# A change to a kernel

A Trainium2 kernel in raw Bass. Each change is traced through the code before it is run; then its result is given, and at the end why.

## The inputs

From the reference program:

~~~python
D_MODEL = 1024
BATCH = 1
SEQ = 256
DEPTH = 4
N_MIXERS = 3
N_A = (DEPTH + 2) // 3
N_B = (DEPTH + 1) // 3
N_C = DEPTH // 3
N_HEADS = 16
HEAD_DIM = D_MODEL // N_HEADS
D_FF = ((8 * D_MODEL // 3 + 127) // 128) * 128
ROPE_THETA = 500000.0
ROT_DIM = HEAD_DIM // 4
Q_BLOCK = 128
EPS = 1e-6
NEG = -1e30
MOBA_BLOCK = 256
MOBA_TOPK = 3
MOBA_Q_CHUNK = 32
MLA_Q_RANK = 384
MLA_KV_RANK = 256
MLA_NOPE = 64
MLA_ROPE = 32
MLA_V = 64
MLA_IN = MLA_Q_RANK + MLA_KV_RANK + MLA_ROPE
DEPTH_2 = 2
H_A = 4
DH_A = 64
W_A = H_A * 2 * DH_A
ROPE_THETA_2 = 10000.0
H_B = 8
N_B_2 = 64
W_B = H_B * N_B_2
R_W = 64
R_A = 64
R_G = 160
RWKV_LN_EPS = 64e-5
H_C = 4
DK_C = 128
DV_C = 128
W_C = H_C * DK_C
HGRN_CHUNK = 32
D_FF_2 = 2816
N_MOD = 9
P_A = 3 * W_A
P_B = 3 * W_B + R_W + R_A + R_G
P_C = 4 * W_C
P_G = 3 * D_MODEL
P_TOTAL = P_A + P_B + P_C + P_G
_drawn_inputs = setup_inputs
def setup_inputs(seed=0):
    out = dict(first_inputs(seed))
    for name, value in second_inputs(seed + 1).items():
        if name != "x":
            out[name + "_2"] = value
    return out
def setup_inputs(seed=0):
    import zlib
    import numpy as np
    out = dict(_drawn_inputs(seed))
    spreads = {}
    factors = {'norm_ffn1': 3.247,
     'norm_ffn2': 3.848,
     'mla_q_norm': 8.0,
     'mla_kv_norm': 8.0,
     'final_norm': 2.759,
     'norm_w_2': 6.021,
     'qk_norm_w_2': 22.105,
     'lambda_qk_2': 5.908,
     'subln_w_2': 200.0,
     'rwkv_w2_2': 4.087,
     'rwkv_a0_2': 8.0,
     'rwkv_k_k_2': 200.0,
     'rwkv_k_a_2': 4.399,
     'rwkv_ln_w_2': 200.0,
     'rwkv_ln_b_2': 200.0,
     'hgrn_lower_bounds_2': 8.0,
     'hgrn_norm_w_2': 37.126}
    for name, (base, spread) in spreads.items():
        noise = np.random.default_rng([zlib.crc32(name.encode()), seed]).standard_normal(out[name].shape)
        drawn = base * np.exp(spread * noise) if base else spread * noise
        out[name] = __import__('jax').numpy.asarray(drawn.astype(out[name].dtype))
    for name, factor in factors.items():
        out[name] = (out[name] * factor).astype(out[name].dtype)
    return out
~~~

## The kernel

This version passes the check below. Parts that the changes do not touch are left out, as marked.

~~~python
import math
from contextlib import ExitStack
import numpy as np
import concourse.bass as bass
from concourse import mybir
F32 = mybir.dt.float32
F32R = mybir.dt.float32r
I32 = mybir.dt.int32
ALU = mybir.AluOpType
ACT = mybir.ActivationFunctionType
AX = mybir.AxisListType
P = 128
D = 1024
KC = D // P
SEQ = 256
NT = SEQ // P
# ... lines 17 to 25 left out
N_PAIRS = N_HEADS // 2
# ... lines 27 to 33 left out
H_A, DH_A = 4, 64
W_A = H_A * 2 * DH_A
H_B, N_B = 8, 64
W_B = H_B * N_B
# ... lines 38 to 44 left out
BC = W_B // P
BLK = 64
LEVELS = [1, 2, 4, 8, 16, 32, 64]
# ... lines 48 to 62 left out
class Step:
    def __init__(self, s, j=None):
        self.s, self.j = s, j
    def n(self, per=1, add=0):
        fixed = per * self.s + add
        return fixed if self.j is None else fixed + self.j * (2 * per)
    def half(self, per, add=0):
        fixed = per * (self.s // 2) + add
        return fixed if self.j is None else fixed + self.j * per
    def plus(self, k):
        return Step(self.s + k, self.j)
    @property
    def odd(self):
        return self.s % 2
class Events:
    def __init__(self, sem, *names):
        self.sem, self.first, self.order = sem, {}, []
        for name, times in names:
            self.first[name] = len(self.order) + 1
            self.order += [name] * times
        self.raised = 0
    def at(self, layer, name, k=0):
        return self.sem, layer * len(self.order) + self.first[name] + k
    def next(self, name):
        assert self.order[self.raised % len(self.order)] == name, (name, self.raised)
        self.raised += 1
        return self.sem, 1
class Counts:
    def __init__(self):
        self.load = 0
        self.ffn = 0
        self.even = 0
        self.odd = 0
# ... lines 96 to 103 left out
        self.sb = 0
        self.lin = 0
# ... lines 106 to 113 left out
        self.first = 0
        self.rows = 0
        self.entries = 0
        self.split = 0
    def dmas(self, w, per):
        first = self.first + (self.first + w.s) % 2
# ... lines 120 to 124 left out
        self.load = self.first = self.first + loads
# ... lines 126 to 134 left out
def program(nc, A, out):
    ctx = ExitStack()
    with ctx:
        def sb(name, shape, dt=F32):
            return ctx.enter_context(nc.sbuf_tensor(name, shape, dt))
        def sem(name):
            return ctx.enter_context(nc.semaphore(name))
        bank = [ctx.enter_context(nc.psum_tensor(f"bank{i}", [P, 512], F32)) for i in range(8)]
        proj_ps = bank[0:2]
        turn_ps = bank[2]
        down_ps = bank[3:7]
        aux_ps = bank[7]
# ... lines 147 to 149 left out
        wproj = [sb_whole(f"wproj{i}", [P, KC * 512]) for i in range(2)]
        wdown = [sb_whole(f"wdown{i}", [P, 2, D]) for i in range(2)]
        xT = sb_whole("xT", [P, KC, SEQ])
# ... lines 153 to 196 left out
        def view(*shape):
            size = int(np.prod(shape))
            at, place[0] = place[0], place[0] + size
            assert place[0] <= ARENA, place[0]
            flat = arena[:, at:at + size]
            names = "abcd"[:len(shape)]
            return flat if len(shape) == 1 else flat.rearrange(
                f"p ({' '.join(names)}) -> p {' '.join(names)}", **dict(zip(names, shape)))
# ... lines 205 to 207 left out
        ident = sb("ident", [P, P])
# ... lines 209 to 266 left out
            return pair_x_hi_parts[c // BC][:, c % BC, :]
        def pair_half(half):
            return slice(half * PAIR_COLS // 2, (half + 1) * PAIR_COLS // 2)
# ... lines 270 to 275 stand in the diff
        mod_acc += [modrow[:].rearrange("p a n -> p (a n)")[:, 2 * D + b * 256:2 * D + (b + 1) * 256]
                    for b in range(MOD_TILES - len(mod_acc))]
# ... lines 278 to 282 left out
        causal_rev = view(NT, SEQ)
        pastneg = view(NT, SEQ)
        grow = view(D)
# ... lines 286 to 291 left out
        rw_r, rw_k, rw_v_, rw_a = (view(BC, SEQ) for _ in range(4))
        rw_kk, rw_p, rw_t0, rw_t1, rw_t2 = (view(BC, SEQ) for _ in range(5))
        rw_xwa, rw_xg1, rw_xg2 = view(SEQ), view(SEQ), view(SEQ)
        kr_all = view(BC, 2, SEQ)
        kh, bh = view(BC, SEQ), view(BC, SEQ)
        k1, b1 = view(BC, SEQ), view(BC, SEQ)
        kr_in = view(BC, 2, P)
        k_end, b_end = view(BC, P), view(BC, P)
        v_tok = view(NT, W_B)
        w_tok, u_neg = view(W_B), view(W_B)
# ... lines 302 to 318 stand in the diff
        h_x = [view(BC, SEQ) for _ in range(2)]
        h_part = [view(8, P), h_t.rearrange("p c s -> p (c s)").rearrange("p (q n) -> p q n", n=P)]
        h_cross = view(4, P)
        h_g = view(NT, W_C)
        h_v = modrow[:, 2, :].rearrange("p (t n) -> p t n", t=NT)
        mla_c = view(NT, MLA_IN)
# ... lines 325 to 330 left out
        proj_done = sem("proj_done")
        d_in = [sem("wdown_in0"), sem("wdown_in1")]
        f_in = [[sem(f"ffn_in{odd}_{half}") for half in range(2)] for odd in range(2)]
        cols_hi, cols_lo = sem("cols_hi"), sem("cols_lo")
        pair_in = [[sem(f"pair_in{odd}_{half}") for half in range(2)] for odd in range(2)]
# ... lines 336 to 355 left out
        ln_ev = sem("ln_ev")
# ... lines 357 to 367 left out
        final_ready = sem("final_ready")
        head_ss, head_rs = sem("head_ss"), sem("head_rs")
# ... lines 370 to 387 stand in the diff
        hg_abs, hg_ln = Events(sem("hgrn_abs"), ("abs", 1)), Events(sem("hgrn_ln"), ("ln", 1))
        hb_abs, hb_ln = Events(sem("hgrn_abs_lb"), ("abs", 1)), Events(sem("hgrn_ln_lb"), ("ln", 1))
        hg_ex = Events(sem("hgrn_exp"), ("ex", n_lv))
        hg_x = Events(sem("hgrn_x"), ("x", n_lv))
        hg_upd = Events(sem("hgrn_upd"), ("upd", n_lv))
        hg_acc = Events(sem("hgrn_acc"), ("acc", n_lv + 1))
        hg_s = Events(sem("hgrn_s"), ("s", n_lv + 1))
        hg_o = Events(sem("hgrn_o"), ("o", n_lv + 1))
        hg_oc = Events(sem("hgrn_oc"), ("oc", 1))
        hg_ss, hg_rs = Events(sem("hgrn_ss"), ("ss", 1)), Events(sem("hgrn_rs"), ("rs", 1))
        hg_out = Events(sem("hgrn_out"), ("out", 1))
        hg_in = Events(sem("hgrn_in"), ("in", 1))
# ... lines 400 to 402 left out
        hy_in = [[sem(f"hybrid_in{which}_{half}") for half in range(2)] for which in range(3)]
        def hybrid_landed(l, b):
            if b in (4, 8, 10):
                return 2, DMA * (3 * l + (4, 8, 10).index(b) + 1)
            if b % 2:
                return 1, DMA * (HYB // 2 * l + b // 2 + 1)
            return 0, DMA * (4 * l + (0, 2, 6, 12).index(b) + 1)
# ... lines 410 to 412 left out
        first_gate = modrow[:, 0, :].rearrange("p (t n) -> p t n", t=NT)
        parts_hi = Events(sem("parts_hi"), ("x", 2), ("o0", 1), ("o1", 1), ("o2", 2), ("y", 4))
# ... lines 415 to 428 left out
        def _(pool):
# ... lines 430 to 432 left out
            nc.gpsimd.affine_select(out=ident[:, :], in_=ident[:, :], compare_op=ALU.not_equal, fill=1.0,
                                    base=0, pattern=[[-1, P]], channel_multiplier=1).then_inc(ident_ready, 1)
# ... lines 435 to 454 left out
            for kb in range(2):
                for kind in range(2):
                    m = prod_mask[:, kb, kind, :]
                    nc.gpsimd.affine_select(out=m, in_=m, compare_op=ALU.is_ge, fill=0.0, base=kind - 1,
                                            pattern=[[1, P]], channel_multiplier=-1)
            for i, m in enumerate(LEVELS):
                nb = P // (2 * m)
                both = lvl[:, i, :].rearrange("p (g h j) -> p g h j", g=nb, h=2)
                nc.gpsimd.memset(both[:, :, 0, :], 0.0)
                half = both[:, :, 1, :]
                nc.gpsimd.affine_select(out=half, in_=half, compare_op=ALU.is_ge, fill=0.0, base=0,
                                        pattern=[[-2 * m, nb], [0, m]], channel_multiplier=1)
# ... lines 467 to 472 stand in the diff
                                    base=P, pattern=[[-P, NT], [-1, SEQ]], channel_multiplier=1)
            nc.gpsimd.affine_select(out=pastneg[:], in_=pastneg[:], compare_op=ALU.is_ge, fill=NEG,
                                    base=P - 1, pattern=[[-P, NT], [-1, SEQ]],
# ... lines 476 to 501 left out
            def mod_part(i):
                first, last = i * MOD_TILES, (i + 1) * MOD_TILES
# ... lines 504 to 545 left out
            for l in range(DEPTH_2):
# ... lines 547 to 554 left out
                    heads_rms(2, 2 * DH_A, EPS)
                for s in range(4 * LV):
                    i, u = divmod(s, 4)
# ... lines 558 to 566 stand in the diff
                pool.wait_ge(*hg_ss.at(l, "ss"))
                power(DK_C, EPS).then_inc(*hg_rs.next("rs"))
                inverse_rms_rows()
        @block.sync
        def _(sp):
            n = Counts()
            def room(st):
                if st.s >= 2:
                    sp.wait_ge(proj_done, st.n(2, -2))
            def ffn(gate, up, down, lead, after=None, small=None, pairs=None):
                def columns(f, w, d, gate=gate, up=up, dst=None, behind_ffn=True):
# ... lines 578 to 584 left out
                    for half in range(2):
                        rows = slice(half * BC, (half + 1) * BC)
# ... lines 587 to 590 left out
                def rows(f, d):
# ... lines 592 to 621 left out
            def heads_in_halves(w_qkv, i, w):
# ... lines 623 to 625 left out
                for half in range(2):
                    chunks = slice(half * BC, (half + 1) * BC)
# ... lines 628 to 657 left out
            def gate_block(l, b, w, lo):
# ... lines 659 to 671 left out
                for half in range(2):
                    chunks = slice(half * kc // 2, (half + 1) * kc // 2)
# ... lines 674 to 680 left out
            def small_loads():
                def row(i, at, vector):
                    rows = vector.shape[0] // P
# ... lines 684 to 739 left out
        def _(pe):
# ... lines 741 to 1266 left out
            def project_half(block, half, banks=proj_ps, free=False):
                w, width = Step(n.load), block[1]
# ... lines 1269 to 1315 left out
            def rwkv(l):
# ... lines 1317 to 1332 left out
                for c in range(BC):
                    dst, cols, g_ps = lora(c)
                    nc.tensor.matmul(g_ps[:, dst], lora_w[:, 1, cols], rw_xg1[:], start=(c % 2 == 0), stop=False,
                                     skip_group_check=True)
# ... lines 1337 to 1340 left out
                last.then_inc(*rw_pe.next("lora"))
# ... lines 1342 to 1347 left out
                def from_state(ps, c, which, start):
                    return nc.tensor.matmul(ps[:, c * P:(c + 1) * P], kr_in[:, c, which, :], state[:, c, :],
                                            start=start and c == 0, stop=not start, skip_group_check=True)
                def of_heads(ps, t, kind, by, start, stop, heads=range(8)):
                    for q in heads:
                        cols = slice(q * N_B, (q + 1) * N_B)
# ... lines 1354 to 1365 stand in the diff
                head_sums((turn_ps, aux_ps)).then_inc(*rw_pe.next("kk_ss"))
                project_f(block_of(3))
                of_v = 2 * n.lin
                pe.wait_ge(ln_ev, of_v - 1)
                token_rows(0, proj_ps[0])
                pe.wait_ge(ln_ev, of_v)
# ... lines 1372 to 1375 left out
                last.then_inc(*rw_pe.next("vtok"))
                token_rows(1, proj_ps[1])
                pe.wait_ge(*rw_v.at(l, "rk"))
                pe.wait_ge(ln_ev, 2 * n.lin)
                head_sums(proj_ps).then_inc(*rw_pe.next("bonus"))
                project_f(HGRN_BLOCKS[1:2], (turn_ps, aux_ps), free=True)
                pe.wait_ge(*rw_act.at(l, "vtok_c"))
                token_rows(0, down_ps[0])
                pe.wait_ge(*rw_v.at(l, "scaled"))
                for c in range(BC):
                    nc.tensor.transpose(down_ps[2][:, c * P:(c + 1) * P], k_end[:, c, :], ident[:, :])
# ... lines 1387 to 1406 stand in the diff
                y_ps = (proj_ps[0], proj_ps[1], turn_ps, aux_ps)
                for u in range(4):
                    pe.wait_ge(*rw_v.at(l, "xt", u))
                    if u == 2:
                        pe.wait_ge(*rw_act.at(l, "wc0"))
# ... lines 1412 to 1467 stand in the diff
                    last = from_state(turn_ps, c, 0, False)
# ... lines 1469 to 1481 stand in the diff
                w_of = {"hi": block_hi(b),
                        "lo": raw_and_lo(b, w.odd)[1][:, 0:kc * 512].rearrange("p (c n) -> p c n", c=kc)}
# ... lines 1484 to 1497 left out
                pe.wait_ge(ln_ev, 2 * n.lin - 1)
                products(0, "hi", "hi", True, False)
                products(0, "lo", "hi", False, False)
                products(0, "hi", "lo", False, True).then_inc(proj_done, 1)
                pe.wait_ge(ln_ev, 2 * n.lin)
# ... lines 1503 to 1506 left out
                products(1, "lo", "hi", False, True).then_inc(proj_done, 1)
                n.loaded(1, 0)
                n.lin += 1
            def hgrn(l):
                def values(i):
                    pe.wait_ge(*hg_acc.at(l, "acc", i))
                    if i == 0:
                        pe.wait_ge(ln_ev, 2 * n.lin)
                    for t in range(NT):
                        for c in range(BC):
                            cols = slice(c * P, (c + 1) * P)
# ... lines 1518 to 1520 left out
                                                        stop=(t == 0 and i == n_lv - 1 and c == BC - 1))
                            elif t == 1:
# ... lines 1523 to 1539 stand in the diff
                turn(BC)
                pe.wait_ge(*hg_in.at(l, "in"))
                pe.wait_ge(*hg_upd.at(l, "upd"))
                for q in range(8):
                    c, toks = q // 2, slice((q % 2) * P, (q % 2 + 1) * P)
                    last = nc.tensor.matmul(down_ps[q // 4][:, (q % 4) * P:(q % 4 + 1) * P], hk[:, c, toks],
                                            hq[:, c, toks], start=True, stop=True)
                last.then_inc(*hg_s.next("s"))
                for i in range(n_lv):
# ... lines 1549 to 1554 stand in the diff
                        for q in range(8):
                            c, toks = q // 2, slice((q % 2) * P, (q % 2 + 1) * P)
                            last = nc.tensor.matmul(banks[q // 4][:, (q % 4) * P:(q % 4 + 1) * P], x[:, c, toks],
# ... lines 1558 to 1565 left out
                pe.wait_ge(*hg_oc.at(l, "oc"))
# ... lines 1567 to 1617 left out
        def _(act):
# ... lines 1619 to 1674 left out
            def ffn(scaled, lead, ffn_next, gain, final=False, besides={}, pairs_next=False):
                def step(k, st, w):
# ... lines 1677 to 1837 left out
            def attend_diff(l):
                pairs, done = H_A, n.diff
                first, loads = n.pair, n.load
# ... lines 1841 to 1939 left out
            def rwkv(l):
# ... lines 1941 to 1945 left out
                def lora_out():
                    act.wait_ge(*rw_pe.at(l, "lora"))
                    w0, a0 = VEC_2["w0"], VEC_2["a0"]
# ... lines 1949 to 1957 left out
                def kk_norm():
# ... lines 1959 to 1962 left out
                    last.then_inc(*rw_act.next("kk_norm"))
# ... lines 1964 to 1972 left out
                act.wait_ge(ln_ev, 2 * n.lin)
                keep(modrow[:, 2, :], proj_ps, range(1))
                act.wait_ge(*rw_pe.at(l, "vtok"))
                for t in range(NT):
                    last = nc.scalar.copy(v_tok[:, t, :], down_ps[t][:, :])
                last.then_inc(*rw_act.next("vtok_c"))
                keep(modrow[:, 2, :], proj_ps, range(1, 2))
                nc.scalar.preload_act_table_set("natural_log_exp_and_others")
                act.wait_ge(*rw_v.at(l, "expo"))
                nc.scalar.activation(kr_all[:, :, 0], kr_all[:, :, 0], ACT.Exp)
                nc.scalar.activation(kr_all[:, :, 1], rw_p, ACT.Exp)
# ... lines 1984 to 1986 left out
                nc.scalar.activation(k_end, k_end, ACT.Exp).then_inc(*rw_act.next("exps"))
                keep(f_raw, (turn_ps, aux_ps), range(2))
                keep(g_raw, (down_ps[0], aux_ps), range(1))
# ... lines 1990 to 2010 stand in the diff
                    act.wait_ge(*rw_pe.at(l, f"o{t}"))
                    nc.scalar.copy(tok[:, t, 0:W_B], proj_ps[t][:, :]).then_inc(*rw_act.next(f"oc{t}"))
            def round_block(l, b, halves=range(2)):
                st = Step(n.load + b)
                kc = BC if b % 2 and b < 12 else KC
                if 2 < b < 12 and b % 2:
                    act.wait_ge(proj_done, 2 * (n.load + b - 2) + 2)
                for half in halves:
                    which, count = hybrid_landed(l, b)
                    act.wait_ge(hy_in[which][half], count)
                    chunks = slice(half * kc // 2, (half + 1) * kc // 2)
                    src = raw_and_lo(b, st.odd)[0][:, 0:kc * 512].rearrange("p (c n) -> p c n", c=kc)
                    nc.scalar.copy(rounded(block_hi(b)[:, chunks, :]), src[:, chunks, :]).then_inc(hy_hi, 1)
            def hgrn(l):
# ... lines 2025 to 2039 left out
                for i, m in enumerate(LEVELS + [P]):
# ... lines 2041 to 2044 left out
                    nc.scalar.activation(e[:, :, 1], f[:, :, 1], ACT.Exp)
                    nc.scalar.activation(e[:, :, 0], g[:, :, 0], ACT.Exp).then_inc(*hg_ex.next("ex"))
                    if i == 0:
# ... lines 2048 to 2054 stand in the diff
                        for half in range(2):
                            chunks = slice(half * BC, (half + 1) * BC)
                            nc.scalar.copy(rounded(xg_hi[:, chunks, :]), xT[:, chunks, :]).then_inc(*parts_hi.next("x"))
                    if i == 2:
                        nc.scalar.copy(rounded(o_hi[0][:]), oT[0][:]).then_inc(*parts_hi.next("o0"))
                    if i == 3:
                        act.wait_ge(*rw_v.at(l, "out"))
                        nc.scalar.copy(rounded(o_hi[1][:]), oT[1][:]).then_inc(*parts_hi.next("o1"))
# ... lines 2063 to 2067 left out
                last.then_inc(*hg_oc.next("oc"))
                nc.scalar.activation(first_gate, first_gate, ACT.Sigmoid).then_inc(first_gate_ready, 1)
            def hybrid(l):
# ... lines 2071 to 2073 left out
                for b in range(0, 12, 2):
                    for t in range(NT if b else 0):
                        if t == 0:
                            act.wait_ge(ln_ev, 2 * (n.lin + b))
                        act.wait_ge(proj_done, 2 * (n.load + b) + 1 + t)
                        nc.scalar.activation(gate[:, t, :], proj_ps[t][:, :], ACT.Sigmoid).then_inc(ln_ev, 1)
# ... lines 2080 to 2092 left out
                for g in range(4):
                    ps, done, seen = ((turn_ps, tr_even, n.even), (aux_ps, tr_odd, n.odd))[g % 2]
# ... lines 2095 to 2104 left out
            def row(i, at, vector):
                rows = vector.shape[0] // P
# ... lines 2107 to 2174 left out
        def _(v):
# ... lines 2176 to 2645 left out
            def rwkv(l):
# ... lines 2647 to 2699 left out
                first = rw_p[:, :, P + BLK - 1:P + BLK].broadcast_to([P, BC, BLK])
# ... lines 2701 to 2703 left out
                V.tensor_tensor(kr_in[:, :, 1, BLK:P], rw_p[:, :, P + BLK:SEQ], first, ALU.add)\
                    .then_inc(*rw_v.next("expo"))
                v.wait_ge(*rw_pe.at(l, "bonus"))
# ... lines 2707 to 2709 left out
                v.wait_ge(*rw_act.at(l, "exps"))
# ... lines 2711 to 2722 left out
                v.sem_inc(*rw_v.next("scaled"))
                q_n = "p q n -> p (q n)"
                for k in range(16):
                    t, q = divmod(k, 8)
                    v.wait_ge(*rw_pe.at(l, "mat", k))
                    V.tensor_tensor(mats(t, q).rearrange(q_n), down_ps[q % 4][:, :],
                                    prod_mask[:].rearrange("p a b n -> p (a b n)"), ALU.mult)\
# ... lines 2730 to 2753 stand in the diff
                v.drain()
                V.tensor_tensor(h_t, h_t, f_in, ALU.max).then_inc(*hg_abs.next("abs"))
                v.wait_ge(*rw_act.at(l, "oc1"))
                o, sq = (tok[:, :, k * W_B:(k + 1) * W_B].rearrange("p t (h d) -> p t h d", d=N_B) for k in range(2))
# ... lines 2758 to 2760 left out
                V.tensor_scalar(ln_ss[:, :], ln_ss[:, :], 1.0 / N_B, None, ALU.mult)
# ... lines 2762 to 2766 left out
                V.tensor_reduce(stats[0], sq, AX.X, ALU.add).then_inc(*rw_v.next("ln_ss"))
                decays(l)
                v.wait_ge(*rw_pool.at(l, "ln_rs"))
                V.tensor_tensor(o, o, stats[1].unsqueeze(3).broadcast_to([P, NT, H_B, N_B]), ALU.mult)\
                    .then_inc(*rw_v.next("ln"))
# ... lines 2772 to 2784 left out
            def rest_of_block(l, b, halves=range(2)):
# ... lines 2786 to 2788 left out
                for half in halves:
                    v.wait_ge(hy_hi, split_count(l, b) + 1 + half)
                    chunks = slice(half * kc // 2, (half + 1) * kc // 2)
                    V.tensor_tensor(rounded(rest[:, chunks, :]), raw[:, chunks, :], block_hi(b)[:, chunks, :],
                                    ALU.subtract).then_inc(hy_lo, 1)
            def hgrn(l):
# ... lines 2795 to 2838 left out
                V.tensor_tensor(rounded(o_lo[0][:]), oT[0][:], o_hi[0][:], ALU.subtract).then_inc(*parts_lo.next("o0"))
# ... lines 2840 to 2846 left out
                for half in range(2):
                    chunks = slice(half * BC, (half + 1) * BC)
# ... lines 2849 to 2854 left out
            def finish_hgrn(l):
                o, _ = hgrn_views()
# ... lines 2857 to 2863 left out
                V.tensor_tensor(rounded(o_lo[1][:]), oT[1][:], o_hi[1][:], ALU.subtract).then_inc(*parts_lo.next("o1"))
# ... lines 2865 to 2876 left out
            def hybrid(l, then):
# ... lines 2878 to 2914 left out
                for g in range(4):
                    if g == 2:
                        rest_of_block(l, 12)
                    ps, copied = ((turn_ps, ev_even), (aux_ps, ev_odd))[g % 2]
# ... lines 2919 to 3040 left out
PAIR_COLS = KC * 384
# ... lines 3042 to 3055 left out
MOD_TILES = DEPTH_2 * N_MOD * D // 256 // MOD_PARTS
# ... lines 3057 to 3063 left out
        part = math.floor(rest * 2.0 ** e) / 2.0 ** e
# ... lines 3065 to 3096 left out
~~~

## The check

Each version is built for the chip and then run in the instruction-level simulator with its race detector on. The run must end, and the outputs must be finite and agree with the reference within bounds. A version can fail by a data race, a semaphore race, a deadlock, NaN or inf, wrong values, a read of memory that it has not written, or a refusal by the build. The simulator fills memory that was never written with NaN and refuses most reads of bytes that still belong to an earlier tile.

## Change 1, to the kernel above

~~~diff
--- before.py
+++ after.py
@@ -270,6 +270,8 @@
         gate = sb("gate", [P, NT, 512])
         lora_w = sb("lora_w", [P, 3, W_B])
         lvl = sb("lvl", [P, len(LEVELS), P])
+        lvl_blocks = sb("lvl_blocks", [P, len(LEVELS) - 1, BLK])
+        ident_blocks = sb("ident_blocks", [P, BLK])
         mod_tile = [mod_zone[:, 0:2 * D].rearrange("p (c n) -> p c n", c=KC),
                     modrow[:].rearrange("p a n -> p (a n)")[:, 0:2 * D].rearrange("p (c n) -> p c n", c=KC)]
         mod_acc = [mod_zone[:, 2 * D + b * 256:2 * D + (b + 1) * 256] for b in range(3 * W_B // 256)]
@@ -302,17 +304,18 @@
         assert place[0] <= ARENA
         place[0] = 0
         mats_first = view(8, 4, P)
-        inv, invT, y_sb, part = ([view(4, P) for _ in range(2)] for _ in range(4))
+        inverses = [view(2, 4, BLK) for _ in range(4)]
+        diag, part = ([view(4, BLK) for _ in range(4)] for _ in range(2))
         kb_tok = view(2, W_B)
         state = view(BC, P)
         place[0] = 9 * BC * SEQ + 3 * SEQ
-        for chains in (inv, invT, y_sb, part):
-            chains += [view(4, P) for _ in range(2)]
+        y_sb = [view(4, BLK) for _ in range(4)]
         late_mats = [x[:].rearrange("p a n -> p (a n)").rearrange("p (q k n) -> p q k n", q=4, k=4) for x in wdown]
         def mats(t, q):
             return mats_first[:, q] if t == 0 else late_mats[q // 4][:, q % 4]
         def chain_mats(u, kind):
             return mats_first[:, 4 * u:4 * u + 4, kind] if u < 2 else late_mats[u - 2][:, :, kind]
+        rows_of = [slice(0, BLK), slice(BLK, P)]
         place[0] = 0
         hq, hk, hf, hs = (view(BC, SEQ) for _ in range(4))
         h_t, h_e = view(BC, SEQ), view(BC, SEQ)
@@ -370,18 +373,17 @@
         small_in = sem("small_in")
         shift_part = sem("shift_part")
         tiles = range(NT)
-        LV = len(LEVELS) - 1
+        LV = len(LEVELS) - 2
         rw_v = Events(sem("rwkv_vector"), ("kk_sq", 1), ("rk", 1), ("expo", 1), ("scaled", 1),
-                      ("mats", 16), ("xt", 4), ("x", 4 * LV), ("un0", 1), ("state_c", 1), ("un1", 1),
+                      ("mats", 16), ("xt", 4), ("x", 4 * LV), ("neg0", 2), ("step0", 2), ("un0", 2), ("state_c", 1),
+                      ("neg1", 2), ("step1", 2), ("un1", 2),
                       ("ln_ss", 1), ("ln", 1), ("out", 1))
         rw_pe = Events(sem("rwkv_tensor"), ("lora", 1), ("kk_ss", 1), ("vtok", 1), ("bonus", 1), ("kb_turn", 1),
-                       ("mat", 16), ("w0", 1), ("x0", 4), ("u0", 1), ("state", 1),
-                       ("w1", 1), ("o0", 1), ("u1", 1), ("o1", 1))
+                       ("mat", 16), ("w0", 1), ("x0", 4), ("first0", 2), ("moved0", 2), ("u0", 2), ("state", 1),
+                       ("w1", 1), ("o0", 1), ("first1", 2), ("moved1", 2), ("u1", 2), ("o1", 1))
         rw_y, rw_z = Events(sem("rwkv_y"), ("y", 4 * LV)), Events(sem("rwkv_z"), ("z", 4 * LV))
-        inv_turned = Events(sem("inverse_turned"), ("turn", 4 * (LV - 1)))
-        inv_copied = Events(sem("inverse_copied"), ("copy", 4 * (LV - 1)))
         rw_act = Events(sem("rwkv_scalar"), ("lora_in", 1), ("lora_out", 1), ("kk_norm", 1), ("vtok_c", 1),
-                        ("exps", 1), ("kb_c", 1), ("wc0", 1), ("x0c", 4), ("yc", 4 * LV), ("wc1", 1),
+                        ("exps", 1), ("kb_c", 1), ("diag", 4), ("wc0", 1), ("x0c", 4), ("yc", 4 * LV), ("wc1", 1),
                         ("oc0", 1), ("oc1", 1))
         rw_pool = Events(sem("rwkv_pool"), ("et", 4 * LV), ("ln_rs", 1))
         n_lv = len(LEVELS) + 1
@@ -467,6 +469,12 @@
                 pool.drain()
                 nc.gpsimd.affine_select(out=half, in_=half, compare_op=ALU.is_ge, fill=0.0, base=m - 1,
                                         pattern=[[2 * m, nb], [0, m]], channel_multiplier=-1)
+            pool.drain()
+            for rows in rows_of:
+                nc.gpsimd.tensor_copy(lvl_blocks[rows], lvl[rows, 0:len(LEVELS) - 1, rows])
+                pool.drain()
+                nc.gpsimd.tensor_copy(ident_blocks[rows], ident[rows, rows])
+                pool.drain()
             nc.gpsimd.affine_select(out=causal[:], in_=causal[:], compare_op=ALU.is_ge, fill=NEG,
                                     base=0, pattern=[[P, NT], [-1, SEQ]], channel_multiplier=1)
             nc.gpsimd.affine_select(out=causal_rev[:], in_=causal_rev[:], compare_op=ALU.is_ge, fill=NEG,
@@ -558,9 +566,9 @@
                     if i:
                         pool.wait_ge(*rw_y.at(l, "y", s - 4))
                     else:
-                        pool.wait_ge(*rw_v.at(l, "mats", 8 * (u // 2) + 7))
-                    nc.gpsimd.tensor_tensor(part[u], chain_mats(u, 2),
-                                            lvl[:, i + 1, :].unsqueeze(1).broadcast_to([P, 4, P]),
+                        pool.wait_ge(*rw_act.at(l, "diag", u))
+                    nc.gpsimd.tensor_tensor(part[u], diag[u],
+                                            lvl_blocks[:, i + 1, :].unsqueeze(1).broadcast_to([P, 4, BLK]),
                                             ALU.mult).then_inc(*rw_pool.next("et"))
                 pool.wait_ge(*rw_v.at(l, "ln_ss"))
                 power(N_B, RWKV_LN_EPS).then_inc(*rw_pool.next("ln_rs"))
@@ -1354,12 +1362,30 @@
                         last = nc.tensor.matmul(ps[:, cols], mats(t, q)[:, kind], by[:, cols], start=start and q == 0, stop=stop,
                                                 skip_group_check=True)
                     return last
-                def inverse_times(t):
-                    for q in range(8):
-                        cols = slice(q * N_B, (q + 1) * N_B)
-                        last = nc.tensor.matmul(aux_ps[:, cols], invT[2 * t + q // 4][:, q % 4], w_tok[:, cols],
-                                                start=True, stop=True)
-                    last.then_inc(*rw_pe.next(f"u{t}"))
+                def block_times(t, blk, x):
+                    name, rows = ("first", "u")[blk], rows_of[blk]
+                    for g in range(2):
+                        if blk:
+                            pe.wait_ge(*rw_v.at(l, f"step{t}", g))
+                        for q in range(4 * g, 4 * g + 4):
+                            cols = slice(q * N_B, (q + 1) * N_B)
+                            last = nc.tensor.matmul(aux_ps[rows, cols], inverses[2 * t + g][rows, 0, q % 4, :], x[rows, cols],
+                                                    start=True, stop=True)
+                        last.then_inc(*rw_pe.next(f"{name}{t}"))
+                def first_moved(t):
+                    for g in range(2):
+                        pe.wait_ge(*rw_v.at(l, f"neg{t}", g))
+                        for q in range(4 * g, 4 * g + 4):
+                            cols = slice(q * N_B, (q + 1) * N_B)
+                            last = nc.tensor.matmul(down_ps[1][BLK:P, cols], mats(t, q)[0:BLK, 2, BLK:P], u_neg[0:BLK, cols],
+                                                    start=True, stop=True)
+                        last.then_inc(*rw_pe.next(f"moved{t}"))
+                def state_part(which, by):
+                    for c in range(BC):
+                        cols = slice(c * P, (c + 1) * P)
+                        last = nc.tensor.matmul(down_ps[0][:, cols], kb_tok[:, which, cols], by[:, cols],
+                                                start=which == 0 and c == 0, stop=which == 1, skip_group_check=True)
+                    return last
                 project_f(block_of(2))
                 pe.wait_ge(*rw_v.at(l, "kk_sq"))
                 pe.wait_ge(*rw_act.at(l, "lora_out"))
@@ -1387,20 +1413,21 @@
                     last = nc.tensor.transpose(down_ps[3][:, c * P:(c + 1) * P], b_end[:, c, :], ident[:, :])
                 last.then_inc(*rw_pe.next("kb_turn"))
                 pe.wait_ge(*rw_act.at(l, "kb_c"))
-                for k in range(16):
+                for k in range(0, 16, 2):
                     t, q = divmod(k, 8)
                     if k >= 4:
-                        pe.wait_ge(*rw_v.at(l, "mats", k - 4))
-                    c, base = q // 2, 64 * (q % 2)
-                    ps = down_ps[q % 4][:, :].rearrange("p (a b n) -> p a b n", a=2, b=2)
-                    rows = slice(base, base + 64)
+                        pe.wait_ge(*rw_v.at(l, "mats", k - 3))
+                    c = q // 2
                     for a, sources in enumerate(((kh, k1), (bh, b1))):
                         for blk, src in enumerate(sources):
                             lo = t * P + blk * BLK
-                            last = nc.tensor.matmul(ps[:, a, :, blk * BLK:(blk + 1) * BLK],
-                                                    src[rows, c, t * P:(t + 1) * P],
-                                                    kr_all[rows, c, :, lo:lo + BLK], start=True, stop=True)
-                    last.then_inc(*rw_pe.next("mat"))
+                            for odd, rows in enumerate(rows_of):
+                                ps = down_ps[(q + odd) % 4][:, :].rearrange("p (a b n) -> p a b n", a=2, b=2)
+                                last = nc.tensor.matmul(ps[:, a, :, blk * BLK:(blk + 1) * BLK],
+                                                        src[rows, c, t * P:(t + 1) * P],
+                                                        kr_all[rows, c, :, lo:lo + BLK], start=True, stop=True)
+                                if (a, blk) == (1, 1):
+                                    last.then_inc(*rw_pe.next("mat"))
                 pe.wait_ge(*rw_v.at(l, "mats", 7))
                 of_heads(turn_ps, 0, 0, v_tok[:, 0], True, True).then_inc(*rw_pe.next("w0"))
                 token_rows(1, aux_ps)
@@ -1412,56 +1439,52 @@
                     if u == 3:
                         pe.wait_ge(ln_ev, 2 * n.lin)
                     for q in range(4):
-                        last = nc.tensor.transpose(y_ps[u][:, q * P:(q + 1) * P], invT[u][:, q, :], ident[:, :])
+                        for rows in rows_of:
+                            last = nc.tensor.matmul(y_ps[u][rows, q * BLK:(q + 1) * BLK], inverses[u][rows, 0, q, :],
+                                                    ident_blocks[rows, :], start=True, stop=True)
                     last.then_inc(*rw_pe.next("x0"))
                 def product_with_inverse(s):
                     i, u = divmod(s, 4)
                     if i:
-                        pe.wait_ge(*inv_copied.at(l, "copy", s - 4))
+                        pe.wait_ge(*rw_v.at(l, "x", s - 4))
                     else:
                         pe.wait_ge(*rw_act.at(l, "x0c", u))
                     pe.wait_ge(*rw_pool.at(l, "et", s))
                     for q in range(4):
-                        last = nc.tensor.matmul(y_ps[u][:, q * P:(q + 1) * P], part[u][:, q, :], inv[u][:, q, :],
-                                                start=True, stop=True)
+                        for rows in rows_of:
+                            last = nc.tensor.matmul(y_ps[u][rows, q * BLK:(q + 1) * BLK], part[u][rows, q, :],
+                                                    inverses[u][rows, 1, q, :], start=True, stop=True)
                     last.then_inc(*rw_y.next("y"))
                 def corrections(s):
                     i, u = divmod(s, 4)
                     pe.wait_ge(*rw_act.at(l, "yc", s))
-                    if s >= 2:
-                        pe.wait_ge(*rw_v.at(l, "x", s - 2))
                     for q in range(4):
-                        last = nc.tensor.matmul(down_ps[s % 2][:, q * P:(q + 1) * P], y_sb[u][:, q, :],
-                                                invT[u][:, q, :], start=True, stop=True)
+                        for rows in rows_of:
+                            last = nc.tensor.matmul(down_ps[u][rows, q * BLK:(q + 1) * BLK], y_sb[u][rows, q, :],
+                                                    inverses[u][rows, 0, q, :], start=True, stop=True)
+                    if i < LV - 1:
+                        for q in range(4):
+                            for rows in rows_of:
+                                last = nc.tensor.matmul(down_ps[u][rows, (4 + q) * BLK:(5 + q) * BLK],
+                                                        inverses[u][rows, 0, q, :], y_sb[u][rows, q, :],
+                                                        start=True, stop=True)
                     last.then_inc(*rw_z.next("z"))
-                def turn_inverse(s):
-                    pe.wait_ge(*rw_v.at(l, "x", s))
-                    if s >= 2:
-                        pe.wait_ge(*inv_copied.at(l, "copy", s - 2))
-                    for q in range(4):
-                        last = nc.tensor.transpose(down_ps[2 + s % 2][:, q * P:(q + 1) * P], invT[s % 4][:, q, :],
-                                                   ident[:, :])
-                    last.then_inc(*inv_turned.next("turn"))
                 product_with_inverse(0)
                 product_with_inverse(1)
                 for s in range(4 * LV):
                     corrections(s)
-                    if 1 <= s <= 4 * (LV - 1):
-                        turn_inverse(s - 1)
                     if s + 2 < 4 * LV:
                         product_with_inverse(s + 2)
                 pe.wait_ge(*rw_v.at(l, "x", 4 * (LV - 1) + 1))
-                inverse_times(0)
+                block_times(0, 0, w_tok)
                 of_heads(turn_ps, 1, 0, v_tok[:, 1], True, False)
-                pe.wait_ge(*rw_v.at(l, "un0"))
-                for c in range(BC):
-                    cols = slice(c * P, (c + 1) * P)
-                    nc.tensor.matmul(down_ps[0][:, cols], kb_tok[:, 0, cols], v_tok[:, 0, cols], start=True,
-                                     stop=False)
-                    last = nc.tensor.matmul(down_ps[0][:, cols], kb_tok[:, 1, cols], u_neg[:, cols],
-                                            start=False, stop=True)
-                last.then_inc(*rw_pe.next("state"))
+                first_moved(0)
                 of_heads(proj_ps[0], 0, 1, v_tok[:, 0], True, False)
+                block_times(0, 1, w_tok)
+                state_part(0, v_tok[:, 0])
+                of_heads(proj_ps[1], 1, 1, v_tok[:, 1], True, False)
+                pe.wait_ge(*rw_v.at(l, "un0", 1))
+                state_part(1, u_neg).then_inc(*rw_pe.next("state"))
                 of_heads(proj_ps[0], 0, 3, u_neg, False, True, range(4))
                 pe.wait_ge(*rw_v.at(l, "state_c"))
                 for c in range(BC):
@@ -1469,13 +1492,27 @@
                 last.then_inc(*rw_pe.next("w1"))
                 of_heads(proj_ps[0], 0, 3, u_neg, False, True, range(4, 8)).then_inc(*rw_pe.next("o0"))
                 for c in range(BC):
-                    from_state(proj_ps[1], c, 1, True)
+                    from_state(proj_ps[1], c, 1, False)
                 pe.wait_ge(*rw_v.at(l, "x", 4 * (LV - 1) + 3))
                 pe.wait_ge(*rw_act.at(l, "wc1"))
-                inverse_times(1)
-                of_heads(proj_ps[1], 1, 1, v_tok[:, 1], False, False)
-                pe.wait_ge(*rw_v.at(l, "un1"))
+                block_times(1, 0, w_tok)
+                first_gate_rows(l, 0, down_ps[3], range(0, 3))
+                first_moved(1)
+                first_gate_rows(l, 0, down_ps[3], range(3, 6))
+                block_times(1, 1, w_tok)
+                first_gate_rows(l, 0, down_ps[3], range(6, 8))
+                pe.wait_ge(*rw_v.at(l, "un1", 1))
                 of_heads(proj_ps[1], 1, 3, u_neg, False, True).then_inc(*rw_pe.next("o1"))
+            def first_gate_rows(l, t, ps, chunks=range(KC)):
+                which, count = hybrid_landed(l, 0)
+                rhs = wproj[Step(n.load).odd][:, :].rearrange("p (c n) -> p c n", c=KC)
+                for c in chunks:
+                    if t == 0 and c % (KC // 2) == 0:
+                        pe.wait_ge(hy_in[which][c // (KC // 2)], count)
+                    last = nc.tensor.matmul(ps[:, :], xT[:, c, t * P:(t + 1) * P], rhs[:, c, :],
+                                            start=(c == 0), stop=(c == KC - 1), skip_group_check=True)
+                if chunks[-1] == KC - 1:
+                    last.then_inc(proj_done, 1)
             def split_linear(l, b, x, w_x, kc, mid=None):
                 w = Step(n.load)
                 x_of = dict(zip(("hi", "lo"), x))
@@ -1523,17 +1560,8 @@
                                 last = nc.tensor.matmul(proj_ps[t][:, cols], h_cross[:, c, :], h_v[:, 0, cols],
                                                         start=False, stop=(c == BC - 1))
                     last.then_inc(*hg_o.next("o"))
-                w = Step(n.load)
-                which, count = hybrid_landed(l, 0)
-                rhs = wproj[w.odd][:, :].rearrange("p (c n) -> p c n", c=KC)
-                for t in range(NT):
-                    pe.wait_ge(*rw_act.at(l, f"oc{t}"))
-                    for c in range(KC):
-                        if t == 0 and c % (KC // 2) == 0:
-                            pe.wait_ge(hy_in[which][c // (KC // 2)], count)
-                        last = nc.tensor.matmul(proj_ps[t][:, :], xT[:, c, t * P:(t + 1) * P], rhs[:, c, :],
-                                                start=(c == 0), stop=(c == KC - 1))
-                    last.then_inc(proj_done, 1)
+                pe.wait_ge(*rw_act.at(l, "oc0"))
+                first_gate_rows(l, 1, proj_ps[0])
                 n.loaded(1, 0)
                 n.lin += 1
                 pe.wait_ge(*rw_v.at(l, "ln"))
@@ -1549,6 +1577,8 @@
                     pe.wait_ge(*hg_x.at(l, "x", i))
                     if i >= 1:
                         pe.wait_ge(*hg_acc.at(l, "acc", i - 1))
+                    if i == 0:
+                        pe.wait_ge(ln_ev, 2 * n.lin - 1)
                     x = h_x[i % 2]
                     banks = down_ps[2:4] if i % 2 == 0 else down_ps[0:2]
                     if i < len(LEVELS):
@@ -1990,21 +2020,23 @@
                 act.wait_ge(*rw_pe.at(l, "kb_turn"))
                 nc.scalar.copy(kb_tok[:, 0], down_ps[2][:, :])
                 nc.scalar.copy(kb_tok[:, 1], down_ps[3][:, :]).then_inc(*rw_act.next("kb_c"))
+                for u in range(4):
+                    act.wait_ge(*rw_v.at(l, "mats", 4 * u + 3))
+                    for rows in rows_of:
+                        last = nc.scalar.copy(diag[u][rows], chain_mats(u, 2)[rows, :, rows])
+                    last.then_inc(*rw_act.next("diag"))
                 act.wait_ge(*rw_pe.at(l, "w0"))
                 nc.scalar.copy(w_tok, turn_ps[:, :]).then_inc(*rw_act.next("wc0"))
                 keep(g_raw, (down_ps[0], aux_ps), range(1, 2))
                 y_ps = (proj_ps[0], proj_ps[1], turn_ps, aux_ps)
                 for u in range(4):
                     act.wait_ge(*rw_pe.at(l, "x0", u))
-                    nc.scalar.copy(inv[u].rearrange("p q n -> p (q n)"), y_ps[u][:, :]).then_inc(*rw_act.next("x0c"))
+                    nc.scalar.copy(inverses[u][:, 1].rearrange("p q n -> p (q n)"),
+                                   y_ps[u][:, 0:4 * BLK]).then_inc(*rw_act.next("x0c"))
                 for s in range(4 * LV):
-                    if 3 <= s < 4 * (LV - 1) + 3:
-                        act.wait_ge(*inv_turned.at(l, "turn", s - 3))
-                        nc.scalar.copy(inv[(s - 3) % 4].rearrange("p q n -> p (q n)"),
-                                       down_ps[2 + (s - 3) % 2][:, :]).then_inc(*inv_copied.next("copy"))
                     act.wait_ge(*rw_y.at(l, "y", s))
                     nc.scalar.copy(y_sb[s % 4].rearrange("p q n -> p (q n)"),
-                                   y_ps[s % 4][:, :]).then_inc(*rw_act.next("yc"))
+                                   y_ps[s % 4][:, 0:4 * BLK]).then_inc(*rw_act.next("yc"))
                 act.wait_ge(*rw_pe.at(l, "w1"))
                 nc.scalar.copy(w_tok, turn_ps[:, :]).then_inc(*rw_act.next("wc1"))
                 for t in range(NT):
@@ -2048,7 +2080,7 @@
                         act.drain()
                         for t in range(NT):
                             act.wait_ge(proj_done, 2 * n.load + 1 + t)
-                            nc.scalar.copy(first_gate[:, t, :], proj_ps[t][:, :]).then_inc(ln_ev, 1)
+                            nc.scalar.copy(first_gate[:, t, :], (down_ps[3], proj_ps[0])[t][:, :]).then_inc(ln_ev, 1)
                         copy_odd(BC, lambda c: vec[:, 1 + l, w + c:w + c + 1],
                                  lambda c: vec[:, 1 + l, b_at + c:b_at + c + 1], oT[1])
                     if i == 1:
@@ -2730,24 +2762,38 @@
                         .then_inc(*rw_v.next("mats"))
                 v.drain()
                 for u in range(4):
-                    V.tensor_tensor(invT[u], chain_mats(u, 2), lvl[:, 0, :].unsqueeze(1).broadcast_to([P, 4, P]),
+                    v.wait_ge(*rw_act.at(l, "diag", u))
+                    V.tensor_tensor(inverses[u][:, 0], diag[u], lvl_blocks[:, 0, :].unsqueeze(1).broadcast_to([P, 4, BLK]),
                                     ALU.mult)
                 v.drain()
                 for u in range(4):
-                    V.tensor_tensor(invT[u], ident[:, :].unsqueeze(1).broadcast_to([P, 4, P]), invT[u],
-                                    ALU.subtract).then_inc(*rw_v.next("xt"))
+                    V.tensor_tensor(inverses[u][:, 0], ident_blocks[:, :].unsqueeze(1).broadcast_to([P, 4, BLK]),
+                                    inverses[u][:, 0], ALU.subtract).then_inc(*rw_v.next("xt"))
                 for s in range(4 * LV):
                     v.wait_ge(*rw_z.at(l, "z", s))
-                    x = invT[s % 4].rearrange(q_n)
-                    V.tensor_tensor(x, x, down_ps[s % 2][:, :], ALU.subtract).then_inc(*rw_v.next("x"))
+                    width = (2 if s < 4 * (LV - 1) else 1) * 4 * BLK
+                    x = inverses[s % 4].rearrange("p w q n -> p (w q n)")[:, 0:width]
+                    V.tensor_tensor(x, x, down_ps[s % 4][:, 0:width], ALU.subtract).then_inc(*rw_v.next("x"))
+                first, second = rows_of
                 for t in range(NT):
                     if t == 1:
                         v.wait_ge(*rw_pe.at(l, "state"))
                         V.tensor_tensor(state, down_ps[0][:, :].rearrange("p (c n) -> p c n", n=P),
                                         headsum[:, :].unsqueeze(1).broadcast_to([P, BC, P]), ALU.mult)\
                             .then_inc(*rw_v.next("state_c"))
-                    v.wait_ge(*rw_pe.at(l, f"u{t}"))
-                    V.tensor_scalar(u_neg, aux_ps[:, :], -1.0, None, ALU.mult).then_inc(*rw_v.next(f"un{t}"))
+                    groups = [slice(4 * g * N_B, 4 * (g + 1) * N_B) for g in range(2)]
+                    for g, cols in enumerate(groups):
+                        v.wait_ge(*rw_pe.at(l, f"first{t}", g))
+                        V.tensor_scalar(u_neg[first, cols], aux_ps[first, cols], -1.0, None,
+                                        ALU.mult).then_inc(*rw_v.next(f"neg{t}"))
+                    for g, cols in enumerate(groups):
+                        v.wait_ge(*rw_pe.at(l, f"moved{t}", g))
+                        V.tensor_tensor(w_tok[second, cols], w_tok[second, cols], down_ps[1][second, cols],
+                                        ALU.add).then_inc(*rw_v.next(f"step{t}"))
+                    for g, cols in enumerate(groups):
+                        v.wait_ge(*rw_pe.at(l, f"u{t}", g))
+                        V.tensor_scalar(u_neg[second, cols], aux_ps[second, cols], -1.0, None,
+                                        ALU.mult).then_inc(*rw_v.next(f"un{t}"))
                 v.wait_ge(ln_ev, 2 * (n.lin + 3))
                 f_in = f_raw.rearrange("p (c s) -> p c s", c=BC)
                 V.tensor_scalar(h_t, f_in, -1.0, None, ALU.mult)
~~~

### Trace

1. The diff, hunk by hunk.
- SBUF: new `lvl_blocks` [128, 6, 64] and `ident_blocks` [128, 64].
- Arena: `inverses` (4 × 512 floats), `diag` and `part` (4 × 256 each), `kb_tok` and `state` move; `y_sb` shrinks; `rows_of` is new.
- Events: `LV` goes from 6 to 5; new events `neg/step/un`, `first/moved/u` and `diag`; `inv_turned` and `inv_copied` are removed.
- Pool: fills the block tables; `part[u]` now comes from `diag[u]`.
- PE: `block_times` (`aux_ps`), `first_moved` (`down_ps[1]`), `state_part` (`down_ps[0]`).
- PE `mat` loop: two heads interleaved over two banks.
- PE `x0`, `y`, `z`: one matmul per 64-row half; `z` goes to `down_ps[u]`.
- PE: `first_gate_rows` into `down_ps[3]` and `proj_ps[0]`; a new `ln_ev` wait.
- ACT: `diag` copies, narrower copies, new `first_gate` sources.
- DVE: `inverses` updates and the grouped `neg/step/un` ops.

2. Arena, in floats.
- `mats_first` 0–4096, `inverses` to 6144, `diag` to 7168, `part` to 8192, `kb_tok` to 9216, `state` to 9728.
- The old layout also ended at 4096 + 4096 + 1024 + 512 = 9728, so `kb_tok` and `state` keep their addresses.
- `y_sb` starts at 9·1024 + 768 = 9984 and ends at 11008; the old tail ended at 14080.
- New SBUF is 1536 + 256 = 1792 bytes per partition. The total cannot be formed from the printed lines.

3. Event order against `next`.
- PE, printed part: mat×16 (8 trips × 2 values of `odd` at `(1, 1)`), w0, x0×4, first0×2, moved0×2, u0×2, state, w1, o0, first1, moved1, u1, o1. This equals the list.
- ACT: kb_c, diag×4, wc0, x0c×4, yc×20, wc1.
- DVE: x×20, neg0, step0, un0, state_c, neg1, step1, un1.
- All the counts agree.

4. The `mat` loop.
- k=0 writes banks 0 and 1, k=2 banks 2 and 3. k=4 reuses 0 and 1 after `"mats", 1`, which covers readers 0 and 1. k=14 waits for mats 11, covering readers 10 and 11 of banks 2 and 3.
- The two row tiles write different banks, since `(q + odd) % 4` differs.
- The even head's increment sits on its last matmul, so DVE's read k meets a finished bank.

5. Per-half matmuls in `x0`, `y`, `z`. Is this two row tiles in one bank?
- Rows 0:64 write partitions 0:64 of `y_ps[u]`; rows 64:128 write partitions 64:128.
- The Trainium skill, "PSUM — Partial Sum Buffer", measures the row-tile collision per bank × quadrant and finds engine pairs clean in different quadrants. These halves are disjoint quadrants.
- `first_moved` uses rows 0:64 and output partitions 64:128, which matches the operands' start partitions. Its earlier writers into `down_ps[1]` finished before DVE's x 17, and neg0 follows that.
- Each matmul has `start=True, stop=True`, so no accumulation is open.

6. Removed waits in `corrections`.
- `down_ps[u]` for step s was last read by x at s−4. `product_with_inverse(s)` waits `"x", s - 4` earlier on PE, so the reuse is ordered.
- For s<4, the earlier readers include the mats ops, which precede xt, and `keep(g_raw, (down_ps[0], aux_ps), …)`, which precedes yc on ACT.
- `inverses[u][:, 1]` is first written by x0c and read after `"x0c", u`. On the last level (s=16..19) width 256 matches the skipped second product.

7. `diag`.
- u=0 waits mats 3 and u=3 waits mats 15. Pool and DVE both wait on `diag`.
- ACT waits for mats 15 before wc0. PE issues all mats before w0 and needs only DVE, so no cycle forms.
- The bytes 6144–7168 held `rw_t0`; their last readers lie in omitted lines, ahead of `scaled`.

8. Accumulation bits.
- `state_part(0)` starts only at c=0. That clears the bank's bits, so c=1..3 overwrite and `state_part(1)` adds.
- `proj_ps[1]` starts at `of_heads(…, True, False)`, and `from_state(…, False)` then adds.
- Both give correct sums.

9. `block_times(t, 0)` against DVE's `neg`. Run t=0:
- g=0: PE writes `aux_ps[0:64, 0:256]`, q=0..3, then raises first0 #0.
- g=1: `if blk:` is false, so PE has no wait and writes `aux_ps[0:64, 256:512]`, q=4..7.
- DVE, g=0: `v.wait_ge(*rw_pe.at(l, f"first{t}", g))`, then it reads `aux_ps[first, cols]`, that is [0:64, 0:256].
- Does anything order that read against PE's g=1 writes? DVE has seen only the first increment. PE waits on no DVE event between the groups.
- Both accesses use bank 7, quadrants 0 and 1. The columns are disjoint, but the same PSUM page states that a TensorE write and a VectorE read in one bank × quadrant collide even on disjoint columns, and that guards must go by bank.
- The old code raised `u{t}` once, after all eight matmuls, and DVE then read the whole bank.
- Finding: an unordered PSUM bank conflict on `aux_ps`.

10. The same pattern recurs twice.
- `first_moved`: g=1 waits only `neg0` #1, then writes `down_ps[1][64:128, 256:512]`. DVE's step g=0 follows neg #1 directly and reads `down_ps[1][64:128, 0:256]` after moved #0. Neither side waits for the other.
- `block_times(t, 1)`: g=1 waits `step` #1 and writes `aux_ps[64:128, 256:512]`, while un g=0 reads [64:128, 0:256] after u #0. This is unordered as well.

11. `first_gate_rows`.
- The t=0 call writes `down_ps[3]` after `"x", 19`, the bank's last read.
- `n.load` does not change on PE between that call and `hgrn` in the printed lines.
- The new `ln_ev, 2 * n.lin - 1` wait, after `n.lin += 1`, covers ACT's t=0 copy before `down_ps[2:4]` is rewritten.
- t=1 uses `proj_ps[0]` after oc0.
- The issue point of the block-0 load is in omitted lines.

12. Algebra. With W = [W1; W2], U1 = T11·W1 and u_neg1 = −U1. The step adds A21·u_neg1 to W2, and U2 = T22·(W2 − A21·U1). This matches (I + A)⁻¹ and the `ident − …` start, so no value fault shows.

13. Weighing. Counts, space, accumulation flags and algebra close. The missing order in step 9 exists on every schedule, in the first hybrid layer, and repeats in step 10. No earlier fault follows from the printed lines. The remaining uncertainty is whether the detector judges PSUM by bank or only by bytes. The forecast is a data race: a PSUM bank conflict on `aux_ps` between DVE's first `neg0` read and PE's second group of matmuls.

Verdict before the run: it fails with a data race (chance of passing: 36 in 100).

### Result

The version failed with a data race.

~~~text
PsumBankConflict: PSUM bank conflict (core 0): DVE READ(bank7) and the earlier PE WRITE(bank7) both use PSUM bank 7, partitions 0-31, and nothing orders them: the earlier instruction is PE instruction #10863 and engine DVE is only synchronized with PE instructions through #10859.
Prior Instruction I-12916 :  PE Matmult out=[dt.float32@bank7_set+448:[[512, 64], [1, 64]]] in=[dt.float32@arena_set+19648:[[20224, 64], [1, 64]], dt.float32@arena_set+4800:[[20224, 64], [1, 64]]] start_tensor_calc=True stop_tensor_calc=True tile_size=(64, 64) tile_position=(0, 0)  update:S[rwkv_tensor]++1
Current Instruction I-25008 : DVE TensorScalarPtr wait:S[rwkv_tensor]>=27 out=[dt.float32@arena_set+19712:[[20224, 64], [1, 256]]] in=[dt.float32@bank7_set:[[512, 64], [1, 256]], -1] op0=AluOpType.mult reverse0=False op1=AluOpType.bypass reverse1=False apply_transpose=False is_tensor_scalar_addr=False is_scalar_tensor_tensor=False is_tensor_tensor_scan=False negate_second_output=False  update:S[rwkv_vector]++1
Prior Instruction Traceback:
  File
~~~

## Trying a fix

Step 9 found it: PE #10863, the last write of group 1 (bank7 column 448), is unordered with `neg0`'s read, whose `rwkv_tensor` wait of 27 reaches only #10859. Step 10 names both repeats. Each DVE read must await both PE groups. The traceback is cut.

~~~diff
--- before.py
+++ after.py
@@ -2784,13 +2784,13 @@
                     groups = [slice(4 * g * N_B, 4 * (g + 1) * N_B) for g in range(2)]
                     for g, cols in enumerate(groups):
-                        v.wait_ge(*rw_pe.at(l, f"first{t}", g))
+                        v.wait_ge(*rw_pe.at(l, f"first{t}", 1))
                         V.tensor_scalar(u_neg[first, cols], aux_ps[first, cols], -1.0, None,
                                         ALU.mult).then_inc(*rw_v.next(f"neg{t}"))
                     for g, cols in enumerate(groups):
-                        v.wait_ge(*rw_pe.at(l, f"moved{t}", g))
+                        v.wait_ge(*rw_pe.at(l, f"moved{t}", 1))
                         V.tensor_tensor(w_tok[second, cols], w_tok[second, cols], down_ps[1][second, cols],
                                         ALU.add).then_inc(*rw_v.next(f"step{t}"))
                     for g, cols in enumerate(groups):
-                        v.wait_ge(*rw_pe.at(l, f"u{t}", g))
+                        v.wait_ge(*rw_pe.at(l, f"u{t}", 1))
                         V.tensor_scalar(u_neg[second, cols], aux_ps[second, cols], -1.0, None,
                                         ALU.mult).then_inc(*rw_v.next(f"un{t}"))
~~~

Index 1 puts both PE groups before the first DVE read of their bank. No cycle forms: PE's second `moved` group needs only `neg` #1, its second `u` group only `step` #1, and DVE raises both beforehand. Counts and space stay as they were. The remaining risk is a later fault hidden by this one, chiefly the early `first_gate_rows` and its wait on `hy_in`, whose load lies in left-out lines. Chance of passing: 84 in 100.

The patched version passed the check.

The patched version passed, so the run found nothing behind the first fault; it was not run on a chip. The patch cures all three overlaps but gives up DVE's read of group 0 while PE writes group 1. "must await both PE groups" is too strict: separate banks for the two groups, or a wait by PE's second group for DVE's read of the first, would also do. No run tested the `moved` and `u` lines alone.

## Why change 1 failed

The rule goes by bank and quadrant, not by columns: the Trainium skill, "PSUM — Partial Sum Buffer", states that a TensorE write and a VectorE read there collide even on disjoint columns. Before the change, the single `u{t}` increment came after all eight matmuls, so the reader met a finished bank.

On a chip an overlap would raise `PSUM_COLLISION` and could return wrong reads (not run).

The trace in hindsight. Two lines of step 1 are false. One says that `kb_tok` and `state` move, while step 2 computes, rightly, that they keep their addresses (8192 and 9216 floats in the old and the new layout). The other calls `un` and `u` new events: `un0`, `un1`, `u0` and `u1` were there before, raised once each, and the change raises each twice. Step 7 writes "bytes 6144–7168" where its sums are in floats. None of these slips bears on the verdict. Step 9 decided it and named the reported pair. The result settles the doubt of step 13: between two engines in PSUM, as here PE and DVE, the detector judges by bank and quadrant, not by bytes. The two further overlaps of step 10 were not reached in the failing run; the patched version orders them too. Steps 2, 7 and 11 rested partly on left-out lines: the SBUF total, the last readers of `rw_t0` and the block-0 load. The patched version keeps the per-half matmuls of step 5 and the early `first_gate_rows` of step 11, and it passed with them.

To carry over. When one increment after a run of matmuls is split into an increment per group, check whether the reader of the first group shares a PSUM bank and quadrant with the next group's writes while nothing orders the two; disjoint columns do not separate them.
